# A change to a kernel

A Trainium2 kernel in raw Bass. Each change is traced through the code before it is run; then its result is given, and at the end why.

## The inputs

From the reference program:

~~~python
D_MODEL = 1024
BATCH = 1
SEQ = 1024
DEPTH = 2
DEC_BATCH = 8
DEC_SEQ = 4
PAST_LEN = 2048
PAGE_SIZE = 128
HEAD_DIM = 64
A_HEADS = 4
A_KV_HEADS = 2
IDX_HEADS = 4
IDX_DIM = 64
TOPK_MAX = 256
Q_BLOCK = 128
B_HEADS = 4
B_DK = 64
B_DV = 64
C_HEADS = 4
C_PATTERNS = ((128, 1), (512, 4), (2048, 16))
C_MAX_WINDOW = 2048
D_HEADS = 4
RET_DECAY_BASE = 5.0
ROPE_BASE = 10000.0
LIN_CHUNK = 64
N_BUCKETS = 32
MAX_DISTANCE = 2048
D_FF = -(-8 * D_MODEL // (3 * 256)) * 256
EPS = 1e-6
NEG_BIG = -1e30
F_FLOOR = 1e-30
D_IN = sum(w for _, w in IN_SPLITS)
MIX_WIDTH = (A_HEADS + C_HEADS + D_HEADS) * HEAD_DIM + B_HEADS * B_DV
kernel_name = 'hymba_style_dsa_hgrn2_dilated_retention_step'
F32 = jnp.float32
_drawn_inputs = setup_inputs
def setup_inputs(seed: int = 0) -> dict:
    key = jax.random.key(seed)
    ks = jax.random.split(key, 20)
    n_pages = PAST_LEN // PAGE_SIZE
    n_used = DEC_BATCH * n_pages
    n_pool = n_used + (n_used + 3) // 4
    c_buf = min(C_MAX_WINDOW, PAST_LEN)
    nrm = lambda k, shape, s: s * jax.random.normal(k, shape, F32)
    page_table = jax.random.permutation(ks[7], n_pool)[:n_used].reshape(DEC_BATCH, n_pages).astype(jnp.int32)
    return {
        'x_prompt': nrm(ks[0], (BATCH, SEQ, D_MODEL), 1.0),
        'x_sample': nrm(ks[1], (DEC_BATCH, DEC_SEQ, D_MODEL), 1.0),
        'cache_a_kv': nrm(ks[2], (DEPTH, n_pool, PAGE_SIZE, 2, A_KV_HEADS, HEAD_DIM), 1.0),
        'cache_a_kidx': nrm(ks[3], (DEPTH, n_pool, PAGE_SIZE, IDX_DIM), 1.0),
        'cache_c_kv': nrm(ks[4], (DEPTH, DEC_BATCH, c_buf, 2, C_HEADS, HEAD_DIM), 1.0),
        'state_hgrn': nrm(ks[5], (DEPTH, DEC_BATCH, B_HEADS, B_DK, B_DV), 1.0),
        'state_ret': nrm(ks[6], (DEPTH, DEC_BATCH, D_HEADS, HEAD_DIM, HEAD_DIM), 1.0),
        'page_table': page_table,
        'norm_mix': 1.0 + nrm(ks[8], (DEPTH, D_MODEL), 0.05),
        'w_in': nrm(ks[9], (DEPTH, D_MODEL, D_IN), D_MODEL ** -0.5),
        'hgrn_lb_logits': nrm(ks[10], (DEPTH, B_HEADS * B_DK), 1.0),
        'hgrn_norm': 1.0 + nrm(ks[11], (DEPTH, B_DV), 0.05),
        'rel_bias': nrm(ks[12], (N_BUCKETS, A_HEADS + C_HEADS), 0.1),
        'w_out': nrm(ks[13], (DEPTH, MIX_WIDTH, D_MODEL), MIX_WIDTH ** -0.5),
        'norm_ffn': 1.0 + nrm(ks[14], (DEPTH, D_MODEL), 0.05),
        'w_gate': nrm(ks[15], (DEPTH, D_MODEL, D_FF), D_MODEL ** -0.5),
        'w_up': nrm(ks[16], (DEPTH, D_MODEL, D_FF), D_MODEL ** -0.5),
        'w_down': nrm(ks[17], (DEPTH, D_FF, D_MODEL), D_FF ** -0.5),
        'norm_final': 1.0 + nrm(ks[18], (D_MODEL,), 0.05),
    }
def setup_inputs(seed=0):
    import zlib
    import numpy as np
    out = dict(_drawn_inputs(seed))
    spreads = {}
    factors = {'rel_bias': 4.374}
    for name, (base, spread) in spreads.items():
        noise = np.random.default_rng([zlib.crc32(name.encode()), seed]).standard_normal(out[name].shape)
        drawn = base * np.exp(spread * noise) if base else spread * noise
        out[name] = jnp.asarray(drawn.astype(out[name].dtype))
    for name, factor in factors.items():
        out[name] = (out[name] * factor).astype(out[name].dtype)
    return out
~~~

## The kernel

This version passes the check below. Parts that the changes do not touch are left out, as marked.

~~~python
from contextlib import ExitStack
import math
import numpy as np
import concourse.bass as bass
from concourse import mybir
F32 = mybir.dt.float32
F32R = mybir.dt.float32r
BF16 = mybir.dt.bfloat16
U32 = mybir.dt.uint32
I32 = mybir.dt.int32
ALU = mybir.AluOpType
ACT = mybir.ActivationFunctionType
AX = mybir.AxisListType.X
P = 128
D = 1024
DEPTH = 2
SEQ = 1024
NB, NT = 8, 4
NS = NB * NT
TT = SEQ + NS
KR = D // P
NCH, CW = 3, TT // 3
TILES = SEQ // P
PAST, PAGE, NPAGE, POOL = 2048, 128, 16, 160
E = 64
H = 4
FF = 2816
FR = FF // P
TOPK = 256
# ... lines 30 to 57 left out
C_BITF = _take(32)
# ... lines 59 to 61 left out
XO, MIX, AQ, AV, BI, CR, CV, SC, SS, QZA, WORK = (
    0, 8448, 16896, 20064, 21252, 23556, 27780, 30084, 35332, 34308, 37412)
SQ, ACC, VAR = (33664, 8448), (35776, 10560), (33664, 11616)
BR, WKEY, IQ, RELU, IQZ, IOWN, FLAGS = 0, 6336, 8448, 11616, 13664, 14176, 11616
# ... lines 66 to 69 left out
SP, SPT = SS, 12592
# ... lines 71 to 100 left out
SCO = [0, 384, 896, 1536, 2304, 3200]
def build(nc, xT, wjobs, gains, consts, bits_u, ropet, decays, onehot, linemask, relb, lblog, ptab,
# ... lines 103 to 105 left out
    with ctx:
        def sb(name, shape, dt=F32, stack=ctx):
            return stack.enter_context(nc.sbuf_tensor(name, shape, dt))
        with ExitStack() as once:
            Hn = sb("Hn", [P, KR, TT], F32, once)
            WS = sb("WS", [P, NSLOT, SLOT], F32, once)
            U = sb("U", [P, WORK], F32, once)
        HnR = sb("HnR", [P, KR, TT], F32R)
        WSR = sb("WSR", [P, NSLOT, SLOT], F32R)
        XHR = sb("XHR", [P, KR, TT], F32R)
# ... lines 116 to 127 left out
        smu = sb("smu", [P, 32], U32)
# ... lines 129 to 131 left out
        PS = ctx.enter_context(nc.psum_tensor("PS", [P, 8, 512], F32))
        PSF = PS[:, :, :].rearrange("p b n -> p (b n)")
# ... lines 134 to 174 left out
        un_ps, un_ev, x_hi, x_lo, wp_hi, wp_lo = map(sem, ("un_ps", "un_ev", "x_hi", "x_lo", "wp_hi", "wp_lo"))
# ... lines 176 to 179 left out
        sc_ps, sc_relu, sc_acc = sem("sc_ps"), sem("sc_relu"), sem("sc_acc")
# ... lines 181 to 191 left out
        as_k, as_qk, as_max, as_exp, as_dg, as_tr, as_pt, as_v, as_os, as_ot, as_mix = map(
            sem, ("as_k", "as_qk", "as_max", "as_exp", "as_dg", "as_tr", "as_pt", "as_v", "as_os", "as_ot", "as_mix"))
# ... lines 194 to 206 left out
        def cst(c, n):
            return CT[:, c:c + n]
        ident = cst(C_ID, P)
        def rows(base, n):
            return U[:, base:base + n * TT].rearrange("p (r t) -> p r t", t=TT)
        aq, iq, br, cr = rows(AQ, 3), rows(IQ, 3), rows(BR, 6), rows(CR, 4)
# ... lines 213 to 215 left out
        dr, zd, gate_d = Hn[:, 0:4, :], Hn[:, 4:8, :], Hn[:, 4:6, :]
# ... lines 217 to 221 left out
        kld, qed = Hn[:, 0:2, :], Hn[:, 2:4, :]
        scs = [U[:, SC + SCO[i - 2]:SC + SCO[i - 2] + (i + 1) * P] for i in range(2, TILES)]
        ss = U[0:NS, SS:SS + SW]
        def bc(ap, axis, n):
            dims = [list(q) for q in ap.ap]
            dims.insert(axis, [0, n])
            return bass.AP(ap.tensor, ap.offset, dims)
# ... lines 229 to 233 left out
        WQ = sm[:, 8:44].rearrange("p (i h) -> p i h", h=4)
        WCOL = sm[:, 44:45]
        CNT, NEED, CGT = sm[:, 45:52], sm[:, 52:59], sm[:, 59:66]
        GMIX, GFFN, HG = sm[:, 66:74], sm[:, 74:82], sm[:, 82:83]
# ... lines 238 to 244 stand in the diff
        NRM_AT = (0, 1, 1)
        def count(which, L, each, n):
            return L * each + (each + n) if which == 1 else n
# ... lines 248 to 250 left out
        def out_hi(m):
            s = m % NSLOT
            if s < 2:
                return HnR[:, 6:8, :].rearrange("p r t -> p (r t)")[:, s * 1024:(s + 1) * 1024]
            return HDHR[:, 4 * TT + (s - 2) * 1024:4 * TT + (s - 1) * 1024]
        def mix_hi(k):
            return HDLR[:, 2048 + k * TT:2048 + (k + 1) * TT] if k < 4 else \
                HDLR[:, 2048 - TT:2048] if k == 4 else HDHR[:, (k - 5) * TT:(k - 4) * TT]
# ... lines 259 to 264 stand in the diff
            return slice(c * CW, (c + 1) * CW)
        BY_ACT = (2 * NSLOT, J_OUT + NSLOT)
        ACT_SUM = [16 * len(range(BY_ACT[0] + i, BY_ACT[1], NSLOT)) for i in range(NSLOT)]
# ... lines 268 to 277 left out
        for r in range(3):
            proj.append((J_A + r, "T", iq[:, r, :], 128))
        proj.append((J_A + 3, "N", na, 132))
        PI = range(0, 4)
        PROJ_NO = {q[0]: n for n, q in enumerate(proj)}
        STEPS_P = []
        for r in range(3):
            STEPS_P.append(("T", (J_A + 4 + r,), (r % 2,), aq[:, r, :], ACT.Copy, E ** -0.5 if r < 2 else 1.0))
# ... lines 286 to 289 left out
        for r in range(4):
            STEPS_P.append(("T", (J_C + r,), ((0, 1, 2, 0)[r],), ctok[:, r, :], ACT.Copy, E ** -0.5 if r < 2 else 1.0))
# ... lines 292 to 302 left out
        UNIT = [sum(3 if q[0] == "T" else 5 for q in STEPS_P[:i]) for i in range(NSTEP + 1)]
        NUNIT = UNIT[NSTEP]
        STEP_OF = {j: i for i, q in enumerate(STEPS_P) for j in q[1]}
        SPLIT_NO = {j: n for n, j in enumerate(range(J_A + 4, J_OUT))}
        def unit_bank(u):
            return 5 + u % 3
        def high_weights(a):
            return HNHR[:, :, :].rearrange("p r t -> p (r t)")[:, WH_AT[a]:WH_AT[a] + 1024]
        KEPT, SENT, sent = {}, {}, [0] * 3
        at_ = 0
        for i in range(S_B, NSTEP):
            KEPT[i] = (at_,) if STEPS_P[i][0] == "T" else (at_ % 2, at_ % 2 + 1)
            SENT[i] = tuple(sent[a] for a in KEPT[i])
# ... lines 316 to 321 stand in the diff
            p = min((j - J_GU) // PJ, NPART)
            return p, j - J_GU - p * PJ, PART if p < NPART else LASTR
# ... lines 324 to 341 left out
        UNITS = [(0, i) for i in range(TILES)] + [(1, i) for i in reversed(range(TILES))]
        GROUPS = [(u, hh, g) for u, (_, i) in enumerate(UNITS) for hh in range(2) for g in range((i + 4) // 4)]
        NU, NG = len(UNITS), len(GROUPS)
        GT = [sum(1 for q in GROUPS if q[0] < u) for u in range(NU + 1)]
        def mine(u):
            return [(n, hh, g) for n, (w, hh, g) in enumerate(GROUPS) if w == u]
# ... lines 348 to 355 left out
        def att_units(k):
            at = (ATT_B, ATT_D)[k]
            return U[:, at:at + 4096].rearrange("p (r a c t) -> p r a c t", r=2, a=2, c=TILES)
        ats = U[0:NS, ATS:ATS + P].rearrange("p (h t) -> p h t", h=H)
        klt = U[:, KT:KT + 2048].rearrange("p (r c e) -> p r c e", r=2, c=TILES)
        sts = U[:, ST:ST + 1024].rearrange("p (c r e) -> p c r e", c=TILES, r=2)
# ... lines 362 to 385 left out
        def _(pool):
# ... lines 387 to 390 left out
            with pool.Fori(0, DEPTH) as L:
# ... lines 392 to 412 left out
                def low_weights(i):
                    for j, a in zip(*STEPS_P[i][1:3]):
                        pool.wait_ge(wp_hi, SPLIT_NO[j] + 1)
                    for j, a in zip(*STEPS_P[i][1:3]):
                        pool.tensor_tensor(out=WSR[:, j % NSLOT, 0:1024], in0=slot(j, 1024),
                                           in1=high_weights(a).bitcast(F32), op=ALU.subtract).then_inc(wp_lo, 1)
# ... lines 419 to 446 left out
        def _(sp):
# ... lines 448 to 452 left out
            with sp.Fori(0, DEPTH) as L:
# ... lines 454 to 460 left out
                def bias_tiles(k, p):
                    for hh, h in enumerate(PAIRS[k][p]):
                        o = BIAS[k][p] + hh * SEQ
                        sp.dma_start(U[:, o:o + SEQ], btile[4 * k + h]).then_inc(bi_in[p], 16)
# ... lines 465 to 481 left out
                sp.wait_ge(un_ev, UNIT[S_B])
# ... lines 483 to 524 left out
                sp.wait_ge(at_add, 2 * TILES)
# ... lines 526 to 575 left out
            for s in range(2 * NCH):
                ks, t = slice(4 * (s % 2), 4 * (s % 2) + 4), slice(s // 2 * CW, (s // 2 + 1) * CW)
                sp.wait_ge(nrm_done, s + 1)
                sp.dma_start(yT[:, ks, t], Hn[:, ks, t]).then_inc(out_dma, 16)
            sp.wait_ge(out_dma, 96)
        @block.tensor
        def _(pe):
# ... lines 583 to 588 left out
            def norm_sums(which, L=0):
                _, acc, done, _ = NRM[which]
                o = ACC[NRM_AT[which]]
                for c in range(NCH):
                    pe.wait_ge(acc, count(which, L, 9, 6 + c + 1))
                    mm(PS[:, (6 + c) % 8, 0:CW], cst(C_ONES, P), U[:, o + c * CW:o + (c + 1) * CW],
                       start=True, stop=True).then_inc(done, 1)
            def project(L, nos):
                for n in nos:
# ... lines 598 to 603 left out
                    if kind == "T":
                        for c in range(NCH):
                            for k in range(KR):
                                if n == 0 and k % 4 == 0:
                                    pe.wait_ge(nrm_done, 2 * c + k // 4 + 1)
                                i = mm(PS[:, base + c, 0:CW], w[:, k, :], Hn[:, k, c * CW:(c + 1) * CW],
                                       start=k == 0, stop=k == KR - 1)
                    else:
                        for t in range(9):
                            m = P if t < 8 else NS
                            for k in range(KR):
                                i = mm(PS[0:m, base + t // 3, (t % 3) * nc_:(t % 3 + 1) * nc_],
                                       Hn[:, k, t * P:t * P + m], w[:, k, :], start=k == 0, stop=k == KR - 1)
# ... lines 617 to 635 stand in the diff
                for p in range(NIK):
                    pe.wait_ge(ik_in[p], 16 * NPAGE)
                    pe.wait_ge(iq_in[p + 4], L * ((1 + (p == 0)) * 16 * NPAGE) + 16 * NPAGE)
# ... lines 639 to 652 left out
            def attend(k, q_at, k_at, v_at):
                def scores(s):
# ... lines 655 to 659 left out
                    for o in range(0, n, 512):
                        w = min(512, n - o)
                        for hh, h in enumerate(PAIRS[k][p]):
# ... lines 663 to 673 left out
                def values(u):
# ... lines 675 to 679 left out
                    for j in range(i + 1):
                        for hh, h in enumerate(PAIRS[k][p]):
# ... lines 682 to 686 left out
                    for hh in range(2):
                        x = 2 * (u % 2) + hh
                        m = mm(PS[hh * 64:hh * 64 + 64, 6, P:2 * P], bc(RC[:, x], 1, 64), ident, start=True, stop=True,
                               skip_group_check=True)
                    m.then_inc(at_pv, 1)
                def turn(u):
                    _, i = UNITS[u]
                    lg = LOG[k] + (u % 2) * 2048
                    for n, hh, g in mine(u):
# ... lines 696 to 699 left out
                        for j in range(4 * g, min(4 * g + 4, i + 1)):
                            o = lg + hh * SEQ + j * P
# ... lines 702 to 718 left out
                        c_bias((0, 1))
            def split_step(i, units=None):
                kind, jobs, ats, _, _, _ = STEPS_P[i]
                pe.wait_ge(wp_hi, max(SPLIT_NO[j] for j in jobs) + 1)
                for c in units or range(UNIT[i + 1] - UNIT[i]):
                    u = UNIT[i] + c
                    if u >= 3:
                        pe.wait_ge(un_ev, u - 2)
                    if kind == "T":
                        hi, lo = high_weights(ats[0]), WSR[:, jobs[0] % NSLOT, 0:1024]
                        out, t = PS[:, unit_bank(u), 0:CW], part(c)
                        for n, (w, x) in enumerate(((hi, XHR), (hi, HnR), (lo, XHR))):
                            if c == 0 and n == 2:
                                pe.wait_ge(wp_lo, SPLIT_NO[jobs[0]] + 1)
                            for k in range(KR):
                                if i == 0 and c == 0 and n == 1:
                                    pe.wait_ge(x_lo, k + 1)
                                m = mm(out, w[:, k * P:(k + 1) * P], x[:, k, t], start=n == 0 and k == 0,
                                       stop=n == 2 and k == KR - 1)
                    else:
# ... lines 739 to 742 left out
                        for q in range(2 if c < 4 else 1):
                            t = (2 * c + q) * P if c < 4 else TT - P
                            out = PS[:, unit_bank(u), q * 256:(q + 1) * 256].rearrange("p (a n) -> p a n", a=2)
                            for n, (w, x) in enumerate(((hi, XHR), (hi, HnR), (lo, XHR))):
# ... lines 747 to 752 left out
            def lane(n):
                g = n % 4
                return slice(32 * g, 32 * g + 32)
            def sample_a(L):
                def scores(seqs):
# ... lines 758 to 765 left out
                    for b in range(5):
                        for n in seqs:
                            q = U[:, QZA + n * 32:QZA + n * 32 + 32]
                            o = KB[n % 3] + b * 512
                            k = U[:, o:o + 512] if b < 4 else aq[:, 2, SEQ:TT]
                            m = mm(PS[lane(n), b, 0:512 if b < 4 else NS], q, k, start=n < 4, stop=False,
                                   skip_group_check=True)
                            if b == 4:
                                m.then_inc(as_k, 1)
# ... lines 775 to 781 stand in the diff
                    for n in seqs:
                        if n in vq_in:
                            pe.wait_ge(vq_in[n], L * (32 * NPAGE) + 32 * NPAGE)
                        else:
                            pe.wait_ge(vp_in[n % 3], 16 * NPAGE * (1 + (n == 4)))
                    for j in range(NPAGE):
                        for n in seqs:
                            p = SPT + j * P
# ... lines 790 to 802 left out
                def own_values():
                    pe.wait_ge(as_pt, 5)
                    for n in range(NB):
                        p = SPT + 16 * P
# ... lines 807 to 810 left out
                    for b in range(2):
                        m = pe.transpose(PS[:, 0, b * P:(b + 1) * P], U[:, SP + b * P:SP + (b + 1) * P], ident)
                    m.then_inc(as_ot, 1)
# ... lines 814 to 820 stand in the diff
                    else:
                        split_step(i)
# ... lines 823 to 825 left out
                        values(MIX_A[i])
                    if i == S_MASK:
                        mask()
# ... lines 829 to 834 stand in the diff
                pe.wait_ge(un_ev, NUNIT)
            def c_keys(seqs, banks):
# ... lines 837 to 888 left out
            def gla(k, steps):
# ... lines 890 to 920 left out
                for s, (l, r, half) in enumerate(steps):
# ... lines 922 to 932 left out
                    if k == 0 and s == 2:
                        pe.wait_ge(as_pt, 7)
# ... lines 935 to 1153 left out
        def _(act):
            def copy(out, in_):
                return act.activation(out, in_, ACT.Copy)
# ... lines 1157 to 1179 left out
            def norm_inverse(which, L=0):
# ... lines 1181 to 1183 left out
                for c in range(NCH):
                    act.wait_ge(done, count(which, L, NCH, c + 1))
                    act.activation(U[:, o + c * CW:o + (c + 1) * CW], PS[:, (6 + c) % 8, 0:CW], ACT.Ln, bias=EPSC,
                                   scale=1.0 / D)
                act.drain()
                for c in range(NCH):
                    v = U[:, o + c * CW:o + (c + 1) * CW]
                    act.activation(v, v, ACT.Exp, scale=-0.5).then_inc(inv, 1)
# ... lines 1192 to 1208 left out
            act.dma_start(bdil[:, :, 384:CK], bass.AP(line, o + 1536, [[LINE, H], [-1, NT], [1, 512]])
                          ).then_inc(line_tab, 16)
            act.dma_start(btile, bass.AP(line, 1155, [[LINE, 8], [-1, P], [1, SEQ]])).then_inc(tile_tab, 16)
            def project(nos):
                for n in nos:
# ... lines 1214 to 1220 left out
                    else:
                        for b in range(NCH):
                            m = 3 if b < 2 else 2
                            copy(dst[:, 3 * b:3 * b + m, :], PS[:, base + b, 0:m * nc_].rearrange(
                                "p (i c) -> p i c", c=nc_)).then_inc(pj_ev, 1)
                        copy(dst[0:NS, 8, :], PS[0:NS, base + 2, 2 * nc_:3 * nc_]).then_inc(pj_ev, 1)
                    if n == 1:
                        act.wait_ge(nrm_done, 2 * NCH)
                        act.wait_ge(x_out, 16)
                        for k in range(KR):
                            copy(XHR[:, k, :], Hn[:, k, :]).then_inc(x_hi, 1)
            def high_part(L, i):
                for j, a in zip(*STEPS_P[i][1:3]):
                    loaded(act, L, j)
                    copy(high_weights(a), slot(j, 1024)).then_inc(wp_hi, 1)
            def split_step(i, units=None):
                kind, _, _, dst, f, scale = STEPS_P[i]
                if i < S_B:
                    for c in range(NCH):
                        u = UNIT[i] + c
                        act.wait_ge(un_ps, u + 1)
                        act.activation(dst[:, part(c)], PS[:, unit_bank(u), 0:CW], f, scale=scale).then_inc(un_ev, 1)
                    return
                at, n = STAGE[KEPT[i][0]], UNIT[i + 1] - UNIT[i]
                for c in units or range(n):
# ... lines 1246 to 1251 left out
                    if kind == "T":
                        if S_C <= i < S_CV and c == NCH - 1:
                            act.activation(crs[:, i - S_C, :], PS[:, unit_bank(u), CW - NS:CW], f, scale=scale)
                        act.activation(U[:, at + c * CW:at + (c + 1) * CW], PS[:, unit_bank(u), 0:CW], f, scale=scale
                                       ).then_inc(un_ev, 1)
                    elif c < 4:
                        copy(U[:, at + c * 512:at + (c + 1) * 512], PS[:, unit_bank(u), :]).then_inc(un_ev, 1)
                    else:
                        copy(U[0:NS, at + 2048:at + 2304], PS[P - NS:P, unit_bank(u), 0:256]).then_inc(un_ev, 1)
                    if c < n - 1:
                        continue
                    act.wait_ge(un_ev, u + 1)
                    if kind == "T":
                        act.dma_start(dst, U[:, at:at + TT]).then_inc(st_out[KEPT[i][0]], 16)
                    else:
                        act.dma_start(dst[:, 0:1152], U[:, at:at + 1152]).then_inc(st_out[KEPT[i][0]], 16)
                        act.dma_start(dst[:, 1152:2048], U[:, at + 1152:at + 2048]).then_inc(st_out[KEPT[i][1]], 16)
# ... lines 1269 to 1285 stand in the diff
                act.wait_ge(ss_ps, 1)
                for o, w in ((0, 1024), (1024, SW - 1024)):
                    act.activation(U[:, AQ + o:AQ + o + w], PSF[:, o:o + w], ACT.Relu, scale=E ** -0.5
# ... lines 1289 to 1291 left out
            def sample_cols(row):
                return row[:, SEQ:TT].rearrange("p (n t) -> p n t", t=NT)
            def spread_iq():
                act.wait_ge(iqz0, 1)
                for h in range(H):
                    a = (h % 2) * 64
                    for g in range(2):
                        copy(diag_rows(IQZ + g * 4 * NT, h)[g * 64:g * 64 + 64, 0:4],
                             sample_cols(iq[:, h // 2, :])[a:a + 64, g * 4:g * 4 + 4])
                for g in range(2):
                    i = copy(U[g * 64:g * 64 + 64, IOWN:IOWN + NS], iq[0:64, 2, SEQ:TT])
# ... lines 1303 to 1307 left out
            def tokens(row):
                return own(row[:, SEQ:TT])
            def spread_q(k):
                act.wait_ge(qz0, k + 1)
                for h in range(H):
                    if k == 0:
                        a, at, src = (h // 2) * 64, QZA, aq[:, h % 2, SEQ:TT]
                    else:
                        a, at, src = (h % 2) * 64, QZC[h // 2], crs[:, h // 2, :]
                    i = act.activation(pairs(U[a:a + 64, at + NT * h:at + NT * h + 1], 144), own(src)[a:a + 64],
                                       ACT.Copy, scale=E ** 0.5)
                i.then_inc(qz, 1)
            def attend(k):
                for s in range(NU + 2):
                    if k == 0 and s == NU // 2:
                        act.wait_ge(as_k, NB + 4)
                        copy(HLOG, PSF[:, 0:CW_KEYS]).then_inc(as_l1, 1)
                    if k == 0 and s == TILES - 1:
                        spread_q(1)
                    if s < NU:
                        _, i = UNITS[s]
                        n = (i + 1) * P
                        for hh in range(2):
                            act.wait_ge(at_add, 2 * (k * NU + s) + hh + 1)
                            o = LOG[k] + (s % 2) * 2048 + hh * SEQ
                            x = 2 * (s % 2) + hh
                            act.activation(U[:, o:o + n], U[:, o:o + n], ACT.Exp, bias=MX[:, x:x + 1], scale=-1.0,
                                           accum_out=RS[:, x:x + 1]).then_inc(at_exp, 1)
                    if s >= 2:
# ... lines 1337 to 1341 left out
                        copy(U[:, o:o + P], PS[:, 6, P:2 * P]).then_inc(at_rb, 1)
            def sample_exp():
                act.wait_ge(as_max, 1)
                act.activation(U[:, SP:SP + SW], PSF[:, 0:SW] , ACT.Exp, bias=SMX, scale=E ** -0.5,
                               accum_out=SRS).then_inc(as_exp, 1)
# ... lines 1347 to 1355 stand in the diff
                    r = h // 2
                    i = copy(tokens(mixa[:, h % 2, :])[r * 64:r * 64 + 64],
                             pairs(PS[r * 64:r * 64 + 64, 0, NT * h:NT * h + 1], 144))
                i.then_inc(as_mix, 1)
            def projections(L):
                for i in range(NSTEP):
# ... lines 1362 to 1382 left out
                    elif i == S_OUT:
                        act.wait_ge(as_v, NB)
                        copy(U[:, SP:SP + 256], PS[:, 1, 0:256]).then_inc(as_os, 1)
                    elif i == S_OUT + 1:
                        sample_mix()
            def c_exp():
                act.wait_ge(as_max, 2)
                act.activation(HLOG, HLOG, ACT.Exp, bias=SMX, scale=-E ** -0.5, accum_out=SRS).then_inc(as_exp, 1)
            def c_turn():
                act.wait_ge(as_tr, 6)
                copy(U[:, CPT[0]:CPT[0] + 512], PS[:, 4, :]).then_inc(as_pt, 1)
                act.wait_ge(as_tr, 7)
                copy(U[:, CPT[4]:CPT[4] + 256], PS[:, 5, 0:256])
                copy(turned(6), PS[:, 5, 256:384])
                copy(U[0:NS, CPT[7]:CPT[7] + P], PS[0:NS, 5, 384:512]).then_inc(as_pt, 1)
            def c_out(half):
                act.wait_ge(as_v, NB + 4 * half + 4)
                copy(U[:, OSC[half]:OSC[half] + 256], PS[:, (7, 4)[half], 0:256]).then_inc(as_os, 1)
            def c_mix():
                act.wait_ge(as_ot, 2)
                for h in range(H):
                    r, a = h // 2, (h % 2) * 64
                    o = r * P + NT * h
                    i = copy(tokens(mixc[:, r, :])[a:a + 64], pairs(PS[a:a + 64, 5, o:o + 1], 272))
                i.then_inc(as_mix, 1)
            def evict_b():
                att = att_units(0)
                for s in range(NB_DVE, len(STEPS_B)):
# ... lines 1411 to 1415 left out
                    prod = PSF[:, 1024 * (s % 3):1024 * (s % 3 + 1)].rearrange("p (g n w) -> p g n w", n=n, w=w)
# ... lines 1417 to 1421 left out
            def states_b():
                for r in range(2):
                    act.wait_ge(g_tr, r + 1)
                    copy(U[:, KT + r * 1024:KT + (r + 1) * 1024], PSF[:, 3072:4096]).then_inc(g_kn, 1)
                act.wait_ge(g_tr, 3)
                copy(U[0:NS, KTS:KTS + 256], PS[0:NS, 7, 0:256]).then_inc(g_kn, 1)
# ... lines 1428 to 1434 left out
            def states_d():
                for r in range(2):
                    act.wait_ge(g_tr, r + 4)
                    copy(U[:, KT + r * 1024:KT + (r + 1) * 1024], PSF[:, 3072:4096]).then_inc(g_kn, 1)
                inverse_b()
                act.wait_ge(g_tr, 6)
                copy(U[0:NS, KTS:KTS + 256], PS[0:NS, 7, 0:256]).then_inc(g_kn, 1)
# ... lines 1442 to 1449 left out
                for half in range(2):
                    copy(mixd[:, :, half * 512:(half + 1) * 512], PS[:, half:half + 3:2, :]).then_inc(g_o, 1)
# ... lines 1452 to 1464 left out
            def inverse_b():
# ... lines 1466 to 1468 left out
                act.activation(z1, z1, ACT.Exp, scale=-0.5).then_inc(g_inv, 1)
            def finish_d():
# ... lines 1471 to 1478 left out
                for c in range(NCH):
                    act.activation(z1[:, :, part(c)], z1[:, :, part(c)], ACT.Exp, scale=-0.5).then_inc(g_inv, 1)
# ... lines 1481 to 1485 left out
            with act.Fori(0, DEPTH) as L:
# ... lines 1487 to 1511 left out
                for s in range(2 * NCH):
                    ks, t = slice(4 * (s % 2), 4 * (s % 2) + 4), slice(s // 2 * CW, (s // 2 + 1) * CW)
                    act.wait_ge(nrm_row, s + 1)
                    copy(HNHR[:, ks, t], Hn[:, ks, t]).then_inc(nrm_hi, 1)
# ... lines 1516 to 1526 left out
        def _(v):
            tt, ts, stt = v.tensor_tensor, v.tensor_scalar, v.scalar_tensor_tensor
            def gather(which, m, L=0):
                sq, acc, _, _ = NRM[which]
                at, tot = SQ[NRM_AT[which]], ACC[NRM_AT[which]]
                if m < KR - 1:
                    v.wait_ge(sq, count(which, L, 10, m + 1))
                    o = at + (m % 2) * TT
                    tt(out=U[:, tot:tot + TT], in0=U[:, tot:tot + TT], in1=U[:, o:o + TT], op=ALU.add).then_inc(acc, 1)
# ... lines 1536 to 1539 left out
            def gather_last(which, c, L=0):
# ... lines 1541 to 1545 left out
                tt(out=t, in0=t, in1=U[:, o:o + CW], op=ALU.add).then_inc(acc, 1)
# ... lines 1547 to 1561 left out
            tt(out=lbd, in0=LBL[:, :, :], in1=bc(lbm, 2, DEPTH), op=ALU.subtract).then_inc(lb_step, 1)
            v.drain()
            gather(2, KR - 1)
            for q in range(5):
                v.wait_ge(line_ps, q + 1)
                tt(out=U[0:8, LSUM + q * 436:LSUM + (q + 1) * 436], in0=PS[0:8, 1 + q, 0:436],
                   in1=U[0:8, INIT + LINE + q * 436:INIT + LINE + (q + 1) * 436], op=ALU.add).then_inc(line_sb, 1)
            v.drain()
            for t in range(NT):
# ... lines 1571 to 1574 left out
                v.tensor_copy(U[0:8, LOWN + t * NS:LOWN + (t + 1) * NS].rearrange("p (n k) -> p n k", k=NT),
                              bc(U[0:8, o:o + NT], 1, NB)).then_inc(line_sb, 1)
            v.wait_ge(lb_step, 2)
            tt(out=lbs, in0=lbd[:, :, 0], in1=lbd[:, :, 1], op=ALU.add)
# ... lines 1579 to 1581 left out
            tt(out=lbd, in0=lbd, in1=bc(lbs, 2, DEPTH), op=ALU.mult)
            v.drain()
            tt(out=lbm, in0=lbd[:, :, 0], in1=lbd[:, :, 1], op=ALU.add)
            tt(out=LBS[:, 0, :], in0=lbd[:, :, 0], in1=lbd[:, :, 0], op=ALU.subtract)
            v.drain()
            tt(out=LBS[:, 1, :], in0=lbm, in1=lbd[:, :, 0], op=ALU.subtract)
            v.drain()
            def halve(hi, lo, x):
                v.tensor_copy(hi, x)
                v.drain()
                return tt(out=lo, in0=x, in1=hi.bitcast(F32), op=ALU.subtract)
            def norm_rows_by(at, gain, c, half, done):
                r = U[:, VAR[at] + c * CW:VAR[at] + (c + 1) * CW]
                for q in range(4 * half, 4 * half + 4):
                    i = stt(out=Hn[:, q, c * CW:(c + 1) * CW], in0=X[:, q, c * CW:(c + 1) * CW],
                            scalar=gain[:, q:q + 1], in1=r, op0=ALU.mult, op1=ALU.mult)
# ... lines 1598 to 1603 left out
            def norm_split():
                for c in range(NCH):
# ... lines 1606 to 1608 left out
                    for half in range(2):
                        k, t = slice(4 * half, 4 * half + 4), slice(c * CW, (c + 1) * CW)
                        v.wait_ge(nrm_hi, 2 * c + half + 1)
                        tt(out=HnR[:, k, t], in0=Hn[:, k, t], in1=HNHR[:, k, t].bitcast(F32), op=ALU.subtract
                           ).then_inc(nrm_done, 1)
            def score():
# ... lines 1615 to 1619 left out
                ts(WQ[:, 0:8, :], na[:, 0:8, P:P + 4], H ** -0.5, None, ALU.mult)
                ts(WQ[0:NS, 8, :], na[0:NS, 8, P:P + 4], H ** -0.5, None, ALU.mult)
                v.drain()
                for h in range(H):
# ... lines 1624 to 1651 stand in the diff
                v.drain()
                v.memset(CNT, 0.0).then_inc(ss_done, 1)
            def select():
                blocks = [(scs[i], P, i) for i in range(6)] + [(ss, NS, 6)]
                v.memset(CAND, 0)
                v.memset(CGT, 0.0)
                v.drain()
                def thresholds(blocks, c, between=lambda b: None):
                    n = c.stop - c.start
                    def counts(op, into):
                        for s, m, i in blocks:
                            w = s.shape[1]
                            ts(U[0:m, JUNK[i]:JUNK[i] + w // 2].bitcast(BF16), s, CANDF[0:m, i:i + 1], None, op, ALU.add,
                               accum_out=into[0:m, i:i + 1])
# ... lines 1666 to 1673 stand in the diff
                    v.drain()
                    tt(out=CAND[:, c], in0=CAND[:, c], in1=bc(BITU[:, 1:2], 1, n)[:, :, 0], op=ALU.bitwise_xor)
                    v.drain()
                    for b in range(1, 32):
                        missed(b)
                        if b < 31:
                            stt(out=CAND[:, c], in0=MISS[:, c], scalar=BITU[:, b + 1:b + 2], in1=CAND[:, c],
                                op0=ALU.bitwise_xor, op1=ALU.bitwise_xor)
                        else:
                            tt(out=CAND[:, c], in0=MISS[:, c], in1=CAND[:, c], op=ALU.bitwise_xor)
# ... lines 1684 to 1686 left out
                    ts(NEED[:, c], CGT[:, c], -1.0, float(TOPK), ALU.mult, ALU.add)
                    v.drain()
                def chosen(s, m, i, at, half):
# ... lines 1690 to 1692 left out
                    ts(eq, s, CANDF[0:m, i:i + 1], None, ALU.is_equal)
                    v.drain()
                    v.tensor_tensor_scan(cum, eq, eq, 0.0, ALU.add, ALU.max)
                    v.drain()
                    stt(out=cum, in0=cum, scalar=NEED[0:m, i:i + 1], in1=eq, op0=ALU.is_le, op1=ALU.mult)
                    v.drain()
                    stt(out=s, in0=s, scalar=CANDF[0:m, i:i + 1], in1=cum, op0=ALU.is_gt, op1=ALU.add)
                    v.drain()
                    to = selected(i + 2) if i < 6 else s
                    return ts(to, s, -1.0, -NEG, ALU.add, ALU.mult)
                def sample_softmax(b):
                    if b == 2:
                        v.wait_ge(as_qk, 1)
                        v.tensor_reduce(SMX, PSF[:, 0:SW], AX, ALU.max)
                        v.drain()
                        ts(SMX, SMX, -E ** -0.5, None, ALU.mult).then_inc(as_max, 1)
# ... lines 1709 to 1711 left out
                thresholds(blocks[6:], slice(6, 7))
                chosen(*blocks[6], FLAGS, SW // 2).then_inc(ss_done, 1)
                thresholds(blocks[0:6], slice(0, 6), sample_softmax)
                v.wait_ge(as_ot, 1)
                def choose(i):
                    chosen(*blocks[i], SS, 512).then_inc(sel, 1)
                    v.drain()
                    if i == 5:
# ... lines 1720 to 1722 left out
                        v.memset(CNT, 0.0).then_inc(ss_done, 1)
                return choose
            def attend(k, choose=None):
                if k == 1:
                    v.wait_ge(out_dma, 144)
                for s in range(NU + 2):
# ... lines 1729 to 1760 left out
                    if s >= 2:
# ... lines 1762 to 1765 left out
                        tt(out=(mixa, mixc)[k][:, p, i * P:(i + 1) * P], in0=PS[:, 6, 0:P], in1=U[:, o:o + P],
                           op=ALU.mult).then_inc(at_mix, 1)
# ... lines 1768 to 1778 left out
            def norm_rows():
                v.reciprocal(SRC, SRS)
                v.drain()
                ts(DG(0), ident, SRC, None, ALU.mult).then_inc(as_dg, 1)
            def c_max():
# ... lines 1784 to 1787 left out
                ts(SMX, SMX, E ** -0.5, None, ALU.mult).then_inc(as_max, 1)
# ... lines 1789 to 1796 left out
            def add_out(L):
                v.wait_ge(x_in, 32)
                for m in range(KR):
                    if 2 <= m < 6:
                        split_out(L, m + 2)
                    for c in range(NCH):
# ... lines 1803 to 1805 left out
                        tt(out=xx, in0=PS[:, UNIT_AT[u % 8], 0:CW], in1=xx, op=ALU.add).then_inc(wo_add, 1)
# ... lines 1807 to 1873 left out
            def gla_b():
# ... lines 1875 to 1879 left out
                def diagonal(s, r, half):
                    v.wait_ge(g_att, s + 1)
                    tt(out=att[:, r, :, 4 * half:4 * half + 4, :],
                       in0=PSF[:, 1024 * (s % 3):1024 * (s % 3 + 1)].rearrange("p (a c t) -> p a c t", a=2, c=4),
                       in1=bc(bc(cst(C_ID, P), 1, 4), 1, 2), op=ALU.mult).then_inc(g_msk, 1)
# ... lines 1885 to 1914 left out
                ts(kg, f0, -1.0, 1.0, ALU.mult, ALU.add).then_inc(g_ready, 1)
                v.memset(U[0:NS, ATS:ATS + P], 0.0)
                tt(out=qf, in0=q, in1=f0, op=ALU.mult).then_inc(g_qf, 1)
# ... lines 1918 to 1935 left out
            def gate_b():
                v.wait_ge(g_sq, 1)
                v.wait_ge(g_gate, 1)
                stt(out=mixb, in0=mixb, scalar=HG, in1=br[:, 4:6, :], op0=ALU.mult, op1=ALU.mult).then_inc(g_gated, 1)
            def finish_b():
                v.wait_ge(g_inv, 1)
                tt(out=mixb, in0=mixb, in1=rows(ZI, 2), op=ALU.mult).then_inc(g_mix, 1)
# ... lines 1943 to 1963 left out
            def gla_d():
# ... lines 1965 to 1967 left out
                for s, (_, r, half) in enumerate(STEPS_D):
                    v.wait_ge(g_att, len(STEPS_B) + s + 1)
                    tt(out=att[:, r, :, 4 * half:4 * half + 4, :],
                       in0=PSF[:, 1024 * (s % 3):1024 * (s % 3 + 1)].rearrange("p (a c t) -> p a c t", a=2, c=4),
                       in1=bc(dec[:, r], 2, 4), op=ALU.mult).then_inc(g_msk, 1)
# ... lines 1973 to 1977 left out
            def finish_d(L):
                z1 = Hn[:, 2:4, :]
                for c in range(NCH):
                    v.wait_ge(g_mean, 2 + c)
                    stt(out=mixd[:, :, part(c)], in0=pair(MEAN_AT[c]), scalar=-1.0, in1=mixd[:, :, part(c)],
                        op0=ALU.mult, op1=ALU.add).then_inc(g_cen, 1)
# ... lines 1984 to 2002 left out
            def ffn_part(L, f, n):
# ... lines 2004 to 2019 left out
                for m in range(KR):
                    for c in range(NCH):
                        v.wait_ge(dn_ps, f * (3 * KR) + 3 * m + c + 1)
                        xx = X[:, m, c * CW:(c + 1) * CW]
                        tt(out=xx, in0=PS[:, 3 * (m % 2) + c, 0:CW], in1=xx, op=ALU.add).then_inc(dn_add, 1)
# ... lines 2025 to 2075 left out
def _constants():
# ... lines 2077 to 2088 left out
    ts, tt = tok[:, None], tok[None]
# ... lines 2090 to 2219 left out
~~~

## The check

Each version is built for the chip and then run in the instruction-level simulator with its race detector on. The run must end, and the outputs must be finite and agree with the reference within bounds. A version can fail by a data race, a semaphore race, a deadlock, NaN or inf, wrong values, a read of memory that it has not written, or a refusal by the build. The simulator fills memory that was never written with NaN and refuses most reads of bytes that still belong to an earlier tile.

## Change 1, to the kernel above

~~~diff
--- before.py
+++ after.py
@@ -238,7 +238,7 @@
         LB, OML, EPSC = sm[:, 83:85], sm[:, 85:87], sm[:, 90:91]
         SMX, SRS, SRC = sm[:, 87:88], sm[:, 88:89], sm[:, 89:90]
         WSEL = sm[:, 96:128]
-        CAND, MISS = smu[:, 0:7], smu[:, 7:14]
+        CAND, MISS = smu[:, 0:7], PS[:, 4, 480:487].bitcast(U32)
         CANDF = CAND.bitcast(F32)
         NRM = ((nrm_sq, nrm_acc, nrm_sum, nrm_inv), (first_sq, first_acc, first_sum, first_inv),
                (first_sq, first_acc, first_sum, first_inv))
@@ -259,6 +259,7 @@
         MEAN_AT, VAR_AT = (6, 0, 2), (4, 6, 0)
         UNIT_AT = (2, 3, 4, 5, 6, 7, 0, 1)
         TURN_AT = (4, 5, 7)
+        TURN_A = (0, 2, 3, 0, 2)
         def pair(at):
             return PS[:, at:at + 2, 0:CW]
         def part(c):
@@ -316,6 +317,7 @@
             for q, a in enumerate(KEPT[i]):
                 sent[a] += 16 * (q + 1)
             at_ = (KEPT[i][-1] + 1) % 3
+        SCORED = [(r, i) for r in range(2) for i in range(2, TILES)]
         def job_bank(n):
             return n % 2 * 3
         def ffn_place(j):
@@ -617,19 +619,17 @@
                     i.then_inc(pj_ps, 1)
             def score_prompt():
                 pe.wait_ge(pj_ev, 4 * len(PI))
-                u = 0
-                for h in range(H):
-                    a, r = (h % 2) * 64, h // 2
-                    for i in range(2, TILES):
-                        if u >= 3:
-                            pe.wait_ge(sc_relu, u - 2)
-                        b, n = 2 * (u % 3), (i + 1) * P
-                        for o in range(0, n, 512):
-                            w = min(512, n - o)
-                            m = mm(PS[:, b + o // 512, 0:w], iq[a:a + 64, r, i * P:(i + 1) * P],
-                                   iq[a:a + 64, 2, o:o + w], start=True, stop=True)
-                        m.then_inc(sc_ps, 1)
-                        u += 1
+                for q, (r, i) in enumerate(SCORED):
+                    if q >= 2:
+                        pe.wait_ge(sc_relu, 2 * (q - 1))
+                    n = (i + 1) * P
+                    for o in range(0, n, 512):
+                        w = min(512, n - o)
+                        for a in range(2):
+                            rows_ = slice(64 * a, 64 * a + 64)
+                            m = mm(PS[:, 4 * (q % 2) + 2 * a + o // 512, 0:w], iq[rows_, r, i * P:(i + 1) * P],
+                                   iq[rows_, 2, o:o + w], start=True, stop=True)
+                    m.then_inc(sc_ps, 1)
             def score_sample(L):
                 pe.wait_ge(sc_relu, 24)
                 pe.wait_ge(iqz, 1)
@@ -775,7 +775,7 @@
                 def turn(b):
                     for j in range(4 * b, min(4 * b + 4, 17)):
                         w = P if j < 16 else NS
-                        m = mm(PS[0:w, (0, 2, 3, 4, 0)[b], (j % 4) * P:(j % 4 + 1) * P],
+                        m = mm(PS[0:w, TURN_A[b], (j % 4) * P:(j % 4 + 1) * P],
                                U[:, SP + j * P:SP + j * P + w], DG(0), start=True, stop=True)
                     m.then_inc(as_tr, 1)
                 def values(seqs):
@@ -814,7 +814,7 @@
                 for i in range(NSTEP):
                     if i == S_TURN + 1:
                         split_step(i, (0,))
-                        pe.wait_ge(as_pt, 1)
+                        pe.wait_ge(as_pt, 2)
                         turn(4)
                         split_step(i, (1, 2))
                         own_values()
@@ -829,6 +829,8 @@
                     elif i == S_TURN:
                         pe.wait_ge(as_dg, 1)
                         for b in range(4):
+                            if b == 3:
+                                pe.wait_ge(as_pt, 1)
                             turn(b)
                     elif i == S_OUT + 1:
                         turn_out()
@@ -1269,17 +1271,16 @@
                         act.dma_start(dst[0:NS, 2048:2304], U[0:NS, at + 2048:at + 2304]
                                       ).then_inc(st_out[KEPT[i][1]], 16)
             def score(L):
-                u = 0
-                for h in range(H):
-                    for i in range(2, TILES):
-                        act.wait_ge(sc_ps, u + 1)
+                for q, (r, i) in enumerate(SCORED):
+                    act.wait_ge(sc_ps, q + 1)
+                    n = (i + 1) * P
+                    for a in range(2):
+                        u = 2 * q + a
                         if u >= 2:
                             act.wait_ge(sc_acc, u - 1)
-                        n = (i + 1) * P
-                        act.activation(U[:, RELU + (u % 2) * SEQ:RELU + (u % 2) * SEQ + n],
-                                       PSF[:, 1024 * (u % 3):1024 * (u % 3) + n], ACT.Relu, scale=E ** -0.5
+                        o = 2048 * (q % 2) + 1024 * a
+                        act.activation(U[:, RELU + a * SEQ:RELU + a * SEQ + n], PSF[:, o:o + n], ACT.Relu, scale=E ** -0.5
                                        ).then_inc(sc_relu, 1)
-                        u += 1
                 act.wait_ge(out_dma, 48)
                 for i in range(2):
                     high_part(L, i)
@@ -1347,9 +1348,9 @@
             def sample_turned(b):
                 act.wait_ge(as_tr, b + 1)
                 if b == 4:
-                    copy(U[0:NS, SPT + 2048:SPT + 2176], PS[0:NS, 0, 0:P]).then_inc(as_pt, 1)
+                    copy(U[0:NS, SPT + 2048:SPT + 2176], PS[0:NS, TURN_A[b], 0:P]).then_inc(as_pt, 1)
                 else:
-                    copy(U[:, SPT + b * 512:SPT + (b + 1) * 512], PS[:, (0, 2, 3, 4)[b], :]).then_inc(as_pt, 1)
+                    copy(U[:, SPT + b * 512:SPT + (b + 1) * 512], PS[:, TURN_A[b], :]).then_inc(as_pt, 1)
             def sample_mix():
                 act.wait_ge(as_ot, 1)
                 for h in range(H):
@@ -1624,28 +1625,28 @@
                     v.tensor_copy(WCOL[h * NS:(h + 1) * NS, :], WQ[0:NS, 8, h:h + 1])
                 v.drain()
                 ts(WSEL, cst(C_TOK, NS), WCOL, None, ALU.mult).then_inc(ss_wsel, 1)
-                u = 0
-                for h in range(H):
-                    for i in range(2, TILES):
-                        v.wait_ge(sc_relu, u + 1)
-                        n = (i + 1) * P
-                        r = U[:, RELU + (u % 2) * SEQ:RELU + (u % 2) * SEQ + n]
-                        w = WQ[:, i, h:h + 1]
-                        if h == 0:
-                            ts(scs[i - 2], r, w, None, ALU.mult).then_inc(sc_acc, 1)
-                        else:
-                            stt(out=scs[i - 2], in0=r, scalar=w, in1=scs[i - 2], op0=ALU.mult, op1=ALU.add
-                                ).then_inc(sc_acc, 1)
-                        u += 1
-                    if h == 0:
-                        v.wait_ge(x_hi, KR)
-                    for k in (2 * h, 2 * h + 1):
-                        tt(out=HnR[:, k, :], in0=Hn[:, k, :], in1=XHR[:, k, :].bitcast(F32), op=ALU.subtract
-                           ).then_inc(x_lo, 1)
-                    v.drain()
+                for q, (r, i) in enumerate(SCORED):
+                    if q == TILES - 2:
+                        v.drain()
+                    n = (i + 1) * P
+                    for a in range(2):
+                        v.wait_ge(sc_relu, 2 * q + a + 1)
+                        x, w = U[:, RELU + a * SEQ:RELU + a * SEQ + n], WQ[:, i, 2 * r + a:2 * r + a + 1]
+                        if r == 0 and a == 0:
+                            ts(scs[i - 2], x, w, None, ALU.mult).then_inc(sc_acc, 1)
+                            continue
+                        if a == 1:
+                            v.drain()
+                        stt(out=scs[i - 2], in0=x, scalar=w, in1=scs[i - 2], op0=ALU.mult, op1=ALU.add
+                            ).then_inc(sc_acc, 1)
+                v.drain()
                 for i in range(2, TILES):
                     d = scs[i - 2][:, i * P:(i + 1) * P]
                     tt(out=d, in0=d, in1=cst(C_TRI, P), op=ALU.add)
+                v.wait_ge(x_hi, KR)
+                for k in range(KR):
+                    tt(out=HnR[:, k, :], in0=Hn[:, k, :], in1=XHR[:, k, :].bitcast(F32), op=ALU.subtract
+                       ).then_inc(x_lo, 1)
                 v.wait_ge(ss_sum, 1)
                 v.tensor_copy(ss[:, 0:PAST], PSF[0:NS, 0:PAST])
                 tt(out=ss[:, PAST:SW], in0=PS[0:NS, 4, 0:NS], in1=CT[0:NS, C_SEQM:C_SEQM + NS], op=ALU.add)
@@ -1666,8 +1667,7 @@
                         v.drain()
                     def missed(b):
                         counts(ALU.is_ge, CNT)
-                        stt(out=MISS[:, c], in0=CNT[:, c], scalar=float(TOPK), in1=bc(cst(C_BITF + b, 1), 1, n)[:, :, 0],
-                            op0=ALU.is_lt, op1=ALU.mult)
+                        ts(MISS[:, c], CNT[:, c], float(TOPK), cst(C_BITF + b, 1), ALU.is_lt, ALU.mult)
                         v.drain()
                     missed(0)
                     ts(CAND[:, c].bitcast(I32), MISS[:, c].bitcast(I32), 31, None, ALU.arith_shift_right)
~~~

### Trace

1. Hunks in the diff's order.
- `MISS` moves from `smu[:, 7:14]` in SBUF to PSUM bank 4, columns 480 to 486, as U32.
- `TURN_A = (0, 2, 3, 0, 2)` is new.
- `SCORED` is new: 12 pairs (r, i).
- PE `score_prompt` pairs two heads per step, banks `4*(q%2)+2*a+o//512`, with `sc_ps` once per pair.
- PE `turn` uses `TURN_A`; the waits on `as_pt` become 2 before `turn(4)` and 1 before `turn(3)`.
- ACT `score` waits `sc_ps` q+1 and does two relus per pair.
- ACT `sample_turned` reads `TURN_A[b]`.
- DVE `score` is reordered, gains drains, and moves the `x_hi` wait and the `x_lo` increments after the triangle add.
- DVE `missed` becomes `ts` with an immediate and a `[P,1]` scalar.

2. Prompt score ring, PE against ACT. q=0 writes within banks 0/1 (a=0) and 2/3 (a=1); q=1 within 4/5 and 6/7. q=2 waits `sc_relu` 2, which is both relus of q=0. q=11 waits 20, which is q=9, the last user of banks 4 to 7. For i=7, n=1024 gives o=0 and 512, so two banks per head. ACT reads from 2048*(q%2)+1024*a, which is the same place. The two row groups (partitions 0-63 and 64-127) write different banks, so the row-tile rule on one bank holds. `sc_ps` sits on the last matmul, and matmuls complete in program order. The score totals are 12 `sc_ps` and 24 `sc_relu`, and `score_sample` waits 24. This ring is sound.

3. Relu buffers and accumulation. Buffer a is rewritten at u after `sc_acc >= u-1`, meaning accumulation u-2 is complete. For u=2 that is 1, for u=23 it is 22. DVE at q=0 does `ts`, then a drain, then `stt` on the same `scs[0]`. At q=6 r becomes 1 and `scs[0]` is read again; the drain at `q == TILES - 2` covers its earlier write. Column `2*r + a` is head h, matching partition half a and row r. Before the triangle add there is `v.drain()`. The dependences are kept.

4. Does the later `x_lo` close a wait cycle? PE issues `score_sample` before the split steps, and that depends on `sc_relu`, `iqz` and presumably `ss_wsel`, which DVE increments before this loop. PE waits for `x_lo` only in `split_step(0)`. DVE then waits `x_hi` KR, which ACT increments in `project` at n==1, before `score`. No cycle shows in the printed lines.

5. Turn banks. `turn(3)` writes bank 0 after `as_pt` 1, the copy of `turn(0)`. `turn(4)` writes bank 2 after `as_pt` 2, the copy of `turn(1)`. `own_values` waits `as_pt` 5, so `turn_out` in bank 0 follows the copy of `turn(3)`. Could the wait inside S_TURN deadlock? ACT must run `sample_turned(0)` before it asks for a unit of step S_TURN+1. The calls stand in the left-out lines 1362 to 1382, so that stays open; PE has finished all units of S_TURN by then.

6. Operands of the new `MISS`. The write is a 4-byte dtype into PSUM from VectorE, legal by the Trainium skill's PSUM page. The `stt` and `tt` readers take `MISS` from PSUM and `CAND` from SBUF, so there is only one PSUM tensor input. `missed(0)` writes every column of `c` before the shift reads it. Bitcasting U32 to I32 keeps size. `ts` computes (CNT < 256) * bit, as the old `stt` did. Legality and values hold.

7. Does another writer hit columns 480 to 486 of bank 4 while `select` runs? The sample keys write `PS[lane(n), 4, 0:NS]`, columns 0 to 31. Turns no longer use bank 4. Split units use `5 + u % 3`. `start=n < 4` clears written bits over the bank but not data. So the bytes survive. The bytes are not the whole question, though: the skill's PSUM page says two engines on one bank and quadrant at once collide even on disjoint columns.

8. Engines on bank 4 during `select`. First pair, DVE against ACT. DVE at b=2 does `v.tensor_reduce(SMX, PSF[:, 0:SW], ...)` and then increments `as_max`. SW is PAST+NS = 2080, so the read covers banks 0 to 3 and columns 0 to 31 of bank 4. ACT in `sample_exp` waits `as_max` 1 and reads `PSF[:, 0:SW]`, bank 4 included, on all partitions. DVE returns to the loop: b=3, `counts`, then `ts(MISS[:, c], ...)` writes bank 4, then `stt` reads it. A wait for `as_exp` between would order them; it could stand only in lines 1684 to 1686 or 1709 to 1711, which are left out. `norm_rows` consumes `SRS`, so such a wait exists somewhere, but nothing printed places it before the write of b=3.

9. Second pair, DVE against PE. `chosen(*blocks[6], ...).then_inc(ss_done, 1)` publishes the sample flags. DVE goes straight into `thresholds(blocks[0:6], slice(0, 6), sample_softmax)`. It writes and reads `MISS` in bank 4 at b=0, 1 and 2 before `v.wait_ge(as_qk, 1)`. PE runs `mask()` at S_MASK, which must accumulate onto the keys opened with `stop=False` over SW columns, hence also bank 4; its body is left out, but `as_qk` is awaited only after those DVE accesses. So the mask matmuls and DVE's `MISS` traffic have no order.

10. Third pair, the sample keys. PE's `scores(seqs)` writes bank 4 for each sequence n, in all four lanes, during the early split steps. DVE at that time runs `thresholds(blocks[6:], slice(6, 7))`: 32 rounds of `MISS` at partitions 0 to 127 of bank 4 (the `ts` spans all partitions of `CNT`). `between` is the empty lambda here, so it has no wait on `as_k`. PE would have to wait for `ss_done` before its keys to be ordered; it waits for the first copy-out of the sample scores at most, and the left-out lines 758 to 765 show nothing further. Formerly `MISS` lay in SBUF and DVE touched no PSUM in these rounds.

11. Weighing. The score regrouping, the drains and the turn waits hold as far as printed. The move of `MISS` into bank 4 puts DVE in a bank that PE fills with keys and mask and ACT reads in the exponential, with no semaphore between. The columns are disjoint, so values would not be changed by overwriting, and a byte-only detector would miss it. The check names PSUM bank conflicts among races, and three separate overlaps are exposed. The first to be met should be the sample keys or mask against `MISS`. A hang from the unseen `sample_turned` order is less likely. The forecast is a data race by a PSUM bank conflict.

Verdict before the run: it fails with a data race (chance of passing: 22 in 100).

### Result

The version failed with a data race.

~~~text
PsumBankConflict: PSUM bank conflict (core 0): PE WRITE(PS) and the earlier DVE READ(PS) both use PSUM bank 4, partitions 0-31, and nothing orders them: the earlier instruction is DVE instruction #165 and engine PE is only synchronized with DVE instructions through #111.
Prior Instruction I-16418 : DVE TensorScalarPtr out=[dt.uint32@smu_set+6:[[32, 128], [1, 1]]] in=[dt.uint32@PS_set+2534:[[4096, 128], [1, 1]], dt.uint32@BITU_set+17:[[32, 128], [1, 1]], dt.uint32@smu_set+6:[[32, 128], [1, 1]]] op0=AluOpType.bitwise_xor reverse0=False op1=AluOpType.bitwise_xor reverse1=False apply_transpose=False is_tensor_scalar_addr=False is_scalar_tensor_tensor=True is_tensor_tensor_scan=False negate_second_output=False 
Current Instruction I-7930 :  PE Matmult out=[dt.float32@PS_set+2048:[[4096, 32], [1, 32]]] in=[dt.float32@U_set+20032:[[37412, 128], [1, 32]], dt.float32@U_set+34308:[[37412, 128], [1, 32]]] start_tensor_calc=True stop_tensor_calc=False tile_size=(128, 32) tile_position=(0, 0)  update:S[as_k]++1
~~~

## Trying a fix

Step 10 found it. `PS_set+2534` is 2048 + 480 + 6, the sample column of `MISS`, read by DVE #165. The PE write at `PS_set+2048`, updating `as_k`, is a sample key, ordered only through #111. The patch gives `MISS` a home outside PSUM: its old SBUF columns.

~~~diff
--- before.py
+++ after.py
@@ -239,5 +239,5 @@
         SMX, SRS, SRC = sm[:, 87:88], sm[:, 88:89], sm[:, 89:90]
         WSEL = sm[:, 96:128]
-        CAND, MISS = smu[:, 0:7], PS[:, 4, 480:487].bitcast(U32)
+        CAND, MISS = smu[:, 0:7], smu[:, 7:14]
         CANDF = CAND.bitcast(F32)
         NRM = ((nrm_sq, nrm_acc, nrm_sum, nrm_inv), (first_sq, first_acc, first_sum, first_inv),
~~~

With `MISS` in `smu`, the threshold rounds touch no PSUM, so the overlaps with keys, mask and exponential all go. The drains still order each `MISS` write before its read, and the shorter `ts` keeps its values. The regrouped scores and `TURN_A` remain. What is left is an unseen consumer of `sc_ps`, now 12, or a left-out order of `sample_turned` against the new `as_pt` waits; both are less likely than a pass. Chance of passing: 84 in 100.

The patched version passed the check.

The pass confirms that `MISS` in `smu[:, 7:14]` removes the conflict, and that the regrouped scores and `TURN_A` waits run to the end; the patched version was not run on a chip. It cures the fault and gives up the PSUM placement of `MISS`. The forecast's "the threshold rounds touch no PSUM" is too wide: at b=2 of the prompt rounds `v.tensor_reduce(SMX, PSF[:, 0:SW], AX, ALU.max)` still reads it, after `as_qk`.

## Why change 1 failed

The deciding rule comes from the message and the Trainium skill's PSUM page: a TensorE write and a VectorE read on one bank and quadrant at the same time raise `PSUM_COLLISION` even at disjoint columns, and can return wrong data. Before the change, `MISS` lay in SBUF, so the sample rounds needed no order against the keys. A chip would be harmed whenever the two accesses overlap in time; that was not run.

The trace in hindsight. Step 10 decided it, and step 7 had prepared it by separating surviving bytes from bank conflict. One sentence of step 11 is false: the check as printed names a data race but does not name PSUM bank conflicts among races; that the simulator reports one as such is shown by the message. The absence of a wait on the PE side in step 10 rested on left-out lines, and the message settles it. Step 8 (ACT's exponential) and step 9 (`mask()`, whose body is left out, and where `sample_softmax` is called) rested on left-out lines too; the failing run stopped earlier and settles neither. The patched version has neither of those two pairs, since `MISS` left bank 4. Step 5's doubt whether the new turn waits can deadlock is settled by the pass: the patched version keeps them, and the run ended; where ACT calls `sample_turned` is still not printed.

To carry over. When scratch moves from SBUF into unused columns of a PSUM bank, list every engine that touches that bank and quadrant during the scratch's life, and require that each access to the scratch is ordered, directly or through other engines, against each access by another engine to that bank and quadrant, since disjoint columns do not prevent a conflict.
